# New staging layout for the mixing and output-projection weights, with earlier prefetch of expert 0's weight slabs

A Trainium2 kernel in raw Bass, reviewed for correctness before it was run.

## The reference

~~~python
import jax, jax.numpy as jnp
from jax import lax
import numpy as np
D_MODEL = 1024
BATCH = 1
SEQ = 512
DEPTH = 1
HEAD_DIM = 64
NSA_HEADS = 8
NSA_KV_GROUPS = 2
FOX_HEADS = 8
ROT_DIM = HEAD_DIM // 4
ROPE_THETA = 500000.0
CMP_BLOCK = 32
CMP_STRIDE = 16
SEL_BLOCK = 64
N_SEL = 8
WINDOW = 512
Q_BLOCK = 128
N_EXPERTS = 32
TOP_K = 4
D_FF = D_MODEL
SWIGLU_ALPHA = 1.702
SWIGLU_LIMIT = 7.0
MOE_BLOCK = 128
NORM_EPS = 1e-6
NEG = -1e30
FORCE_BONUS = 1e4
NSA_Q = NSA_HEADS * HEAD_DIM
NSA_KV = NSA_KV_GROUPS * HEAD_DIM
NSA_GATE = NSA_HEADS * 3
FOX_W = FOX_HEADS * HEAD_DIM
IN_SIZES = [NSA_Q, NSA_KV, NSA_KV, NSA_KV, NSA_KV, NSA_KV, NSA_KV, NSA_GATE, FOX_W, FOX_W, FOX_W, FOX_HEADS, D_MODEL, D_MODEL]
IN_COLS = sum(IN_SIZES)
IN_SPLITS = [int(v) for v in np.cumsum(IN_SIZES)[:-1]]
kernel_name = 'hybrid_nsa_fox_moe_block'
def rms_norm(x, g):
    xf = x.astype(jnp.float32)
    y = xf * lax.rsqrt(jnp.mean(xf * xf, axis=-1, keepdims=True) + NORM_EPS)
    return (y * g.astype(jnp.float32)).astype(x.dtype)
def masked_softmax(logits, mask):
    l = jnp.where(mask, logits.astype(jnp.float32), NEG)
    return jnp.where(mask, jax.nn.softmax(l, axis=-1), 0.0)
def partial_rope(x, positions):
    freqs = ROPE_THETA ** (-jnp.arange(0, ROT_DIM, 2, dtype=jnp.float32) / ROT_DIM)
    ang = positions.astype(jnp.float32)[..., None] * freqs
    cos, sin = jnp.cos(ang)[:, :, None, :], jnp.sin(ang)[:, :, None, :]
    xr = x[..., :ROT_DIM].astype(jnp.float32)
    x1, x2 = xr[..., :ROT_DIM // 2], xr[..., ROT_DIM // 2:]
    rot = jnp.concatenate([x1 * cos - x2 * sin, x2 * cos + x1 * sin], axis=-1)
    return jnp.concatenate([rot.astype(x.dtype), x[..., ROT_DIM:]], axis=-1)
def compress_blocks(kv, pos_emb, w1, w2):
    B, S, G, DH = kv.shape
    n_c = (S - CMP_BLOCK) // CMP_STRIDE + 1
    idx = np.arange(n_c)[:, None] * CMP_STRIDE + np.arange(CMP_BLOCK)[None, :]
    blk = kv[:, idx] + pos_emb[None, None, :, None, :]
    blk = jnp.moveaxis(blk, 3, 2).reshape(B, n_c, G, CMP_BLOCK * DH)
    return jax.nn.gelu(blk @ w1) @ w2
def nsa_mixer(q, k_c, v_c, k_s, v_s, k_w, v_w, gate_logits, positions, cmp_pos_emb, cmp_w1, cmp_w2):
    B, S = q.shape[:2]
    G, HPG, DH = NSA_KV_GROUPS, NSA_HEADS // NSA_KV_GROUPS, HEAD_DIM
    scale = DH ** -0.5
    n_q = S // Q_BLOCK
    q = q.reshape(B, S, NSA_HEADS, DH)
    k_c, v_c, k_s, v_s, k_w, v_w = [a.reshape(B, S, G, DH) for a in (k_c, v_c, k_s, v_s, k_w, v_w)]
    t = jnp.arange(S)
    kcmp = compress_blocks(k_c, cmp_pos_emb[0], cmp_w1[0], cmp_w2[0])
    vcmp = compress_blocks(v_c, cmp_pos_emb[1], cmp_w1[1], cmp_w2[1])
    n_c = kcmp.shape[1]
    cmp_end = jnp.arange(n_c) * CMP_STRIDE + CMP_BLOCK - 1
    cmp_mask = cmp_end[None, :] <= t[:, None]
    qg = q.reshape(B, S, G, HPG, DH)
    logits = jnp.einsum('bsghd,bcgd->bghsc', qg, kcmp) * scale
    p_cmp = masked_softmax(logits, cmp_mask)
    o_c = jnp.einsum('bghsc,bcgd->bsghd', p_cmp.astype(vcmp.dtype), vcmp).reshape(B, S, NSA_HEADS, DH)
    n_sb = S // SEL_BLOCK
    n_sel = min(N_SEL, n_sb)
    ci = np.arange(n_c)[:, None] * CMP_STRIDE
    sj = np.arange(n_sb)[None, :] * SEL_BLOCK
    overlap = jnp.asarray(((ci < sj + SEL_BLOCK) & (ci + CMP_BLOCK > sj)).astype(np.float32))
    imp = jnp.einsum('bghsc,cj->bgsj', p_cmp, overlap)
    blk_id = jnp.arange(n_sb)[None, :]
    cur = (t // SEL_BLOCK)[:, None]
    valid = blk_id * SEL_BLOCK <= t[:, None]
    forced = (blk_id == 0) | (blk_id == cur) | (blk_id == cur - 1)
    score = jnp.where(forced, imp + FORCE_BONUS, jnp.where(valid, imp, NEG))
    _, sel_idx = lax.top_k(score, n_sel)
    q_r = partial_rope(q, positions).reshape(B, S, G, HPG, DH)
    k_s = partial_rope(k_s, positions)
    k_w = partial_rope(k_w, positions)
    q_blk = jnp.moveaxis(q_r.reshape(B, n_q, Q_BLOCK, G, HPG, DH), 1, 0)
    ks_blk = k_s.reshape(B, n_sb, SEL_BLOCK, G, DH).transpose(0, 3, 1, 2, 4)
    vs_blk = v_s.reshape(B, n_sb, SEL_BLOCK, G, DH).transpose(0, 3, 1, 2, 4)
    idx_blk = jnp.moveaxis(sel_idx.reshape(B, G, n_q, Q_BLOCK, n_sel), 2, 0)
    bi = jnp.arange(B)[:, None, None, None]
    gi = jnp.arange(G)[None, :, None, None]
    def sel_step(args):
        qb, ib, i = args
        tq = i * Q_BLOCK + jnp.arange(Q_BLOCK)
        kg = ks_blk[bi, gi, ib]
        vg = vs_blk[bi, gi, ib]
        lg = jnp.einsum('bqghd,bgqnkd->bgqhnk', qb, kg) * scale
        kpos = ib[..., None] * SEL_BLOCK + jnp.arange(SEL_BLOCK)
        mask = (kpos <= tq[:, None, None])[:, :, :, None].reshape(B, G, Q_BLOCK, 1, n_sel * SEL_BLOCK)
        p = masked_softmax(lg.reshape(B, G, Q_BLOCK, HPG, n_sel * SEL_BLOCK), mask)
        p = p.reshape(B, G, Q_BLOCK, HPG, n_sel, SEL_BLOCK).astype(vg.dtype)
        return jnp.einsum('bgqhnk,bgqnkd->bqghd', p, vg)
    o_s = lax.map(sel_step, (q_blk, idx_blk, jnp.arange(n_q)))
    o_s = jnp.moveaxis(o_s, 0, 1).reshape(B, S, NSA_HEADS, DH)
    kw_pad = jnp.pad(k_w, ((0, 0), (WINDOW, 0), (0, 0), (0, 0)))
    vw_pad = jnp.pad(v_w, ((0, 0), (WINDOW, 0), (0, 0), (0, 0)))
    def win_step(args):
        qb, i = args
        start = i * Q_BLOCK
        kb = lax.dynamic_slice_in_dim(kw_pad, start, WINDOW + Q_BLOCK, axis=1)
        vb = lax.dynamic_slice_in_dim(vw_pad, start, WINDOW + Q_BLOCK, axis=1)
        kpos = start - WINDOW + jnp.arange(WINDOW + Q_BLOCK)
        tq = start + jnp.arange(Q_BLOCK)
        mask = (kpos[None, :] <= tq[:, None]) & (kpos[None, :] > tq[:, None] - WINDOW) & (kpos[None, :] >= 0)
        lg = jnp.einsum('bqghd,bkgd->bgqhk', qb, kb) * scale
        p = masked_softmax(lg, mask[:, None, :]).astype(vb.dtype)
        return jnp.einsum('bgqhk,bkgd->bqghd', p, vb)
    o_w = lax.map(win_step, (q_blk, jnp.arange(n_q)))
    o_w = jnp.moveaxis(o_w, 0, 1).reshape(B, S, NSA_HEADS, DH)
    g = jax.nn.sigmoid(gate_logits.reshape(B, S, NSA_HEADS, 3)).astype(q.dtype)
    o = g[..., 0:1] * o_c + g[..., 1:2] * o_s + g[..., 2:3] * o_w
    return o.reshape(B, S, NSA_HEADS * DH)
def fox_mixer(q, k, v, f_logit, f_bias):
    B, S = q.shape[:2]
    H, DH = FOX_HEADS, HEAD_DIM
    scale = DH ** -0.5
    n_q = S // Q_BLOCK
    q, k, v = [a.reshape(B, S, H, DH) for a in (q, k, v)]
    log_f = jax.nn.log_sigmoid(f_logit.astype(jnp.float32) + f_bias.astype(jnp.float32))
    c = lax.cumsum(log_f, axis=1).transpose(0, 2, 1)
    q_blk = jnp.moveaxis(q.reshape(B, n_q, Q_BLOCK, H, DH), 1, 0)
    c_blk = jnp.moveaxis(c.reshape(B, H, n_q, Q_BLOCK), 2, 0)
    kpos = jnp.arange(S)
    def step(args):
        qb, cq, i = args
        tq = i * Q_BLOCK + jnp.arange(Q_BLOCK)
        lg = jnp.einsum('bqhd,bshd->bhqs', qb, k).astype(jnp.float32) * scale + (cq[..., None] - c[:, :, None, :])
        p = masked_softmax(lg, kpos[None, :] <= tq[:, None]).astype(v.dtype)
        return jnp.einsum('bhqs,bshd->bqhd', p, v)
    o = lax.map(step, (q_blk, c_blk, jnp.arange(n_q)))
    return jnp.moveaxis(o, 0, 1).reshape(B, S, H * DH)
def moe(h, router_w, router_b, w1, b1, w2, b2):
    B, S, D = h.shape
    T = B * S
    xt = h.reshape(T, D)
    logits = (xt @ router_w + router_b).astype(jnp.float32)
    top_v, top_i = lax.top_k(logits, TOP_K)
    gate = jax.nn.softmax(top_v, axis=-1)
    A = T * TOP_K
    flat_e = top_i.reshape(A)
    flat_tok = jnp.repeat(jnp.arange(T, dtype=jnp.int32), TOP_K)
    flat_w = gate.reshape(A)
    order = jnp.argsort(flat_e, stable=True)
    se, stok, sw = flat_e[order], flat_tok[order], flat_w[order]
    counts = jnp.zeros((N_EXPERTS,), jnp.int32).at[flat_e].add(1)
    padded = (counts + MOE_BLOCK - 1) // MOE_BLOCK * MOE_BLOCK
    start = jnp.cumsum(counts) - counts
    pend = jnp.cumsum(padded)
    pstart = pend - padded
    dest = pstart[se] + jnp.arange(A, dtype=jnp.int32) - start[se]
    nb = -(-A // MOE_BLOCK) + N_EXPERTS
    buf_tok = jnp.full((nb * MOE_BLOCK,), T, jnp.int32).at[dest].set(stok)
    buf_w = jnp.zeros((nb * MOE_BLOCK,), jnp.float32).at[dest].set(sw)
    blk_e = jnp.minimum(jnp.searchsorted(pend, jnp.arange(nb, dtype=jnp.int32) * MOE_BLOCK, side='right'), N_EXPERTS - 1)
    xin = jnp.concatenate([xt, jnp.zeros((1, D), xt.dtype)], axis=0)[buf_tok].reshape(nb, MOE_BLOCK, D)
    def expert_block(args):
        xb, e = args
        hc = xb @ w1[e] + b1[e]
        gt = jnp.minimum(hc[:, :D_FF], SWIGLU_LIMIT)
        up = jnp.clip(hc[:, D_FF:], -SWIGLU_LIMIT, SWIGLU_LIMIT)
        glu = gt * jax.nn.sigmoid(SWIGLU_ALPHA * gt)
        return ((up + 1.0) * glu) @ w2[e] + b2[e]
    y = lax.map(expert_block, (xin, blk_e)).reshape(nb * MOE_BLOCK, D)
    y = y * buf_w[:, None].astype(y.dtype)
    out = jnp.zeros((T + 1, D), y.dtype).at[buf_tok].add(y)[:T]
    return out.reshape(B, S, D)
def setup_inputs(seed: int = 0) -> dict:
    key = jax.random.key(seed)
    ks = jax.random.split(key, 20)
    L, D, E, F = DEPTH, D_MODEL, N_EXPERTS, D_FF
    nrm = lambda k, shape: jax.random.normal(k, shape, jnp.float32)
    return {
        'x': nrm(ks[0], (BATCH, SEQ, D)),
        'positions': jax.random.randint(ks[1], (BATCH, 1), 0, 1024, jnp.int32) + jnp.arange(SEQ, dtype=jnp.int32)[None, :],
        'norm1_g': 1.0 + 0.02 * nrm(ks[2], (L, D)),
        'w_in': nrm(ks[3], (L, D, IN_COLS)) * D ** -0.5,
        'cmp_pos_emb': 0.1 * nrm(ks[4], (L, 2, CMP_BLOCK, HEAD_DIM)),
        'cmp_w1': nrm(ks[5], (L, 2, CMP_BLOCK * HEAD_DIM, HEAD_DIM)) * (CMP_BLOCK * HEAD_DIM) ** -0.5,
        'cmp_w2': nrm(ks[6], (L, 2, HEAD_DIM, HEAD_DIM)) * HEAD_DIM ** -0.5,
        'fox_f_bias': 2.0 + 0.5 * nrm(ks[7], (L, FOX_HEADS)),
        'w_proj_nsa': nrm(ks[8], (L, NSA_Q, D)) * NSA_Q ** -0.5,
        'w_proj_fox': nrm(ks[9], (L, FOX_W, D)) * FOX_W ** -0.5,
        'w_out': nrm(ks[10], (L, D, D)) * D ** -0.5,
        'norm2_g': 1.0 + 0.02 * nrm(ks[11], (L, D)),
        'router_w': nrm(ks[12], (L, D, E)) * D ** -0.5,
        'router_b': 0.01 * nrm(ks[13], (L, E)),
        'expert_w1': nrm(ks[14], (L, E, D, 2 * F)) * D ** -0.5,
        'expert_b1': 0.01 * nrm(ks[15], (L, E, 2 * F)),
        'expert_w2': nrm(ks[16], (L, E, F, D)) * F ** -0.5,
        'expert_b2': 0.01 * nrm(ks[17], (L, E, D)),
        'norm_f_g': 1.0 + 0.02 * nrm(ks[18], (D,)),
    }
def reference(x, positions, norm1_g, w_in, cmp_pos_emb, cmp_w1, cmp_w2, fox_f_bias, w_proj_nsa, w_proj_fox, w_out, norm2_g, router_w, router_b, expert_w1, expert_b1, expert_w2, expert_b2, norm_f_g):
    for l in range(DEPTH):
        h = rms_norm(x, norm1_g[l])
        (nq, nkc, nvc, nks, nvs, nkw, nvw, ngate, fq, fk, fv, ff, gate_nsa, gate_fox) = jnp.split(h @ w_in[l], IN_SPLITS, axis=-1)
        o_nsa = nsa_mixer(nq, nkc, nvc, nks, nvs, nkw, nvw, ngate, positions, cmp_pos_emb[l], cmp_w1[l], cmp_w2[l])
        o_fox = fox_mixer(fq, fk, fv, ff, fox_f_bias[l])
        mixed = jax.nn.sigmoid(gate_nsa) * (o_nsa @ w_proj_nsa[l]) + jax.nn.sigmoid(gate_fox) * (o_fox @ w_proj_fox[l])
        x = x + mixed @ w_out[l]
        x = x + moe(rms_norm(x, norm2_g[l]), router_w[l], router_b[l], expert_w1[l], expert_b1[l], expert_w2[l], expert_b2[l])
    return rms_norm(x, norm_f_g)
_drawn_inputs = setup_inputs
def setup_inputs(seed=0):
    import zlib
    import numpy as np
    out = dict(_drawn_inputs(seed))
    spreads = {}
    factors = {'expert_b1': 8.0, 'expert_b2': 8.0, 'norm_f_g': 2.908}
    for name, (base, spread) in spreads.items():
        noise = np.random.default_rng([zlib.crc32(name.encode()), seed]).standard_normal(out[name].shape)
        drawn = base * np.exp(spread * noise) if base else spread * noise
        out[name] = __import__('jax').numpy.asarray(drawn.astype(out[name].dtype))
    for name, factor in factors.items():
        out[name] = (out[name] * factor).astype(out[name].dtype)
    return out
~~~

## The kernel before

This version passed the check below.

Parts that the change does not touch are left out, as marked.

~~~python
from contextlib import ExitStack
import numpy as np
import concourse.bass as bass
from concourse import mybir
F32 = mybir.dt.float32
BF16 = mybir.dt.bfloat16
F16 = mybir.dt.float16
I32 = mybir.dt.int32
ALU = mybir.AluOpType
ACT = mybir.ActivationFunctionType
AX = mybir.AxisListType
P = 128
S = 512
D = 1024
NT = S // P
NK = D // P
DH = 64
NH = 8
G = 2
HPG = NH // G
CB, CS = 32, 16
NC = (S - CB) // CS + 1
ROT = DH // 4
E = 32
TOPK = 4
F = D
TG = 32
NG = 3
CAP = NG * TG
MAX_EXTRA = (TOPK * S - 1) // (CAP + 1)
NX = 24
EPS = 1e-6
UNPLACED = 1024.0
PIECE = 2048.0
HOT_PARTS = ((0, 4), (4, 16), (16, E))
NEG = -1e30
SCALE = DH ** -0.5
ALPHA, LIMIT = 1.702, 7.0
SIZES = [NH * DH] + [G * DH] * 6 + [NH * 3] + [NH * DH] * 3 + [NH, D, D]
(C_Q, C_KC, C_VC, C_KS, C_VS, C_KW, C_VW, C_GATE, C_FQ, C_FK, C_FV, C_FF, C_GN, C_GF) = [
    int(v) for v in np.cumsum([0] + SIZES[:-1])]
N_SMALL = C_FQ - C_KC + NH
N_VW = P + NH * 3 + NH
NCP = 32
P_OFF = {3: 0, 2: 512, 0: 896, 1: 1024}
P_LEN = 1280
PT_OFF = {0: 0, 1: 4, 3: 7, 2: 8}
PT_FILLS = [[(0, 0), (0, 1), (0, 2), (0, 3)], [(1, 1), (1, 2), (1, 3), (3, 3)], [(2, 2), (2, 3)]]
SCORE_ORDER = [(1, 1), (0, 3), (1, 3), (0, 0), (0, 2), (1, 0), (1, 2), (0, 1)]
MAGIC = 1.5 * 2.0 ** 23
TWO_PI = 2 * np.pi
# ... lines 52 to 66 left out
PAIRS = NH // 2
PRE = (["hT%d" % c for c in range(NK)] + ["kc", "vc", "ks", "kw", "vs", "vw0", "vw1", "gn0", "gf0", "swks", "swkw",
       "ffT", "gn1", "gf1", "hkv", "cq", "gn2", "gf2", "kcmp", "vcmp", "q", "gn3", "gf3", "swq"])
BANKS = 8
SHARED, O_BANK, W0, W1 = 2, 5, 6, 7
NSA_BODY = [("cmp", W1), ("q", W0), ("gn", W1), ("pc", W0), ("swq", W0), ("gf", W0)]
NSA_LAST = [("cmp", W1), ("fq", W0), ("fk", W1), ("pc", W0), ("fv", W0)]
FOX_BODY = [("fq", W0), ("fk", W1), ("fv", W0)]
FOX_LAST = [("gn", W0), ("gf", W1)]
GATES_PRE = NK - PAIRS
class Fills:
    def __init__(self, start, names, i=0):
        self.bank = dict(names)
        self.at = {}
        self.per = {W0: 0, W1: 0}
        for n, b in names:
            self.at[n] = start[b] + self.per[b]
            self.per[b] += 1
        self.i = i
    def __call__(self, name):
        b = self.bank[name]
        return b, self.at[name] + self.i * self.per[b]
class PreFills:
    def __call__(self, name):
# ... lines 91 to 94 left out
N_NSA = {b: sum(n % BANKS == b for n in range(len(PRE))) for b in (W0, W1)}
N_NSA_LAST = later(N_NSA, NSA_BODY, PAIRS - 1)
N_FOX = later(N_NSA_LAST, NSA_LAST, 1)
N_FOX_LAST = later(N_FOX, FOX_BODY, PAIRS - 1)
N_WORK = later(N_FOX_LAST, FOX_LAST, 1)
DVE_NSA = 27
DVE_FOX = 9
def hybrid_block(nc, x, positions, norm1_g, w_in, cmp_pos_emb, cmp_w1, cmp_w2, fox_f_bias, w_proj_nsa,
                 w_proj_fox, w_out, norm2_g, router_w, router_b, expert_w1, expert_b1, expert_w2,
                 expert_b2, norm_f_g, rope_freqs, out):
    with ExitStack() as ctx:
        def sb(name, shape, dt=F32):
            return ctx.enter_context(nc.sbuf_tensor(name, shape, dt))
        def sem(name):
            return ctx.enter_context(nc.semaphore(name))
        x_v = x[0].rearrange("(t p) d -> p t d", p=P)
        w_in_v = w_in[0].rearrange("(c p) n -> p c n", p=P)
        w_out_v = w_out[0].rearrange("(c p) n -> p c n", p=P)
        out_v = out[0].rearrange("(t p) d -> p t d", p=P)
        decay_d = nc.dram_tensor("decay", (2, NH, S), F32, kind="Internal").ap()
        ring = sb("ring", [P, 12, 2048])
        stage = ring[:, 6:12, :].rearrange("p a b -> p (a b)")
        ring_f = ring[:, 0:6, :].rearrange("p a b -> p (a b)")
        w_gate = [[ring_f[:, 1024 * (2 * b + n):1024 * (2 * b + n + 1)].rearrange("p (c n) -> p c n", c=NK)
                   for n in range(2)] for b in range(2)]
        gate_raw = ring_f[:, 4096:4096 + NK * 2 * S].rearrange("p (c n s) -> p c n s", c=NK, n=2)
        def staged(at, *dims):
            n = int(np.prod(dims))
            v = stage[:, at:at + n]
            return v.rearrange("p (a b) -> p a b", a=dims[0]) if len(dims) == 2 else v.rearrange(
                "p (a b c) -> p a b c", a=dims[0], b=dims[1])
        w_small = staged(0, NK, N_SMALL)
        o1 = NK * N_SMALL
        w_q = staged(o1, NK, P)
        o2 = o1 + NK * P
        w_c1 = staged(o2, 2, 16, DH)
        w_c2 = staged(o2 + 2 * 16 * DH, 2, DH)
        pos_c = staged(o2 + 2 * 16 * DH + 2 * DH, 2, 16)
        w_fox = staged(0, 3, NK, P)
        xs = sb("xs", [P, NT, D])
        hT = sb("hT", [P, NK, S])
# ... lines 136 to 183 left out
        c_query = lf[:, 1, :, :]
        hid = pcT[:, 0:3 * G * NC].rearrange("p (m g c) -> p m g c", m=3, g=G)
        hbias = sb("hbias", [P, 1])
        freq = sb("freq", [P, 1])
        ang = oT_nsa[:, :, :]
        ps = ctx.enter_context(nc.psum_tensor("ps", [P, 8, 512], F32))
        o_bank = ps[:, O_BANK, :]
        def work(b):
            return ps[:, b, :]
        def scores(h, t):
            bank, at = {3: (3 * h, 0), 2: (3 * h + 1, 0), 0: (3 * h + 1, 384), 1: (SHARED, 2 * P * h)}[t]
            return ps[:, bank, at:at + P * (t + 1)]
        def turned_at(h, k):
            return ps[:, SHARED, 2 * P * h:2 * P * (h + 1)] if k == 2 else ps[:, 3 * h + k, :]
        rows_loaded = [sem("rows_loaded%d" % t) for t in range(NT)]
        small_loaded = sem("small_loaded")
        pos_loaded = sem("pos_loaded")
        w_kv_loaded = sem("w_kv_loaded")
        w_small_loaded = sem("w_small_loaded")
        w_cmp_loaded = sem("w_cmp_loaded")
        w_q_loaded = sem("w_q_loaded")
        w_gate_loaded = [sem("w_gate_loaded%d" % b) for b in range(2)]
        w_fqk_loaded = sem("w_fqk_loaded")
        w_fv_loaded = sem("w_fv_loaded")
        decay_stored = sem("decay_stored")
        decay_rows = sem("decay_rows")
        consts = sem("consts")
        act_step = sem("act_step")
        dve_step = sem("dve_step")
        pool_step = sem("pool_step")
        pe_took, pool_took, dve_took = sem("pe_took"), sem("pool_took"), sem("dve_took")
        squares = sem("squares")
        root = sem("root")
        power = sem("power")
        mean_sq = sem("mean_sq")
        x_normed = sem("x_normed")
        work_full = [sem("work_full%d" % b) for b in range(BANKS)]
        work_free = [sem("work_free%d" % b) for b in range(BANKS)]
        angles = sem("angles")
        sines = sem("sines")
        raw_k_ready = sem("raw_k_ready")
        pool_rope = sem("pool_rope")
        rope_done = sem("rope_done")
        arg_ready = sem("arg_ready")
        func_ready = sem("func_ready")
        lf_ready = sem("lf_ready")
        decay_ready = sem("decay_ready")
        hid_ready = sem("hid_ready")
        cmp_ready = sem("cmp_ready")
        q_ready = sem("q_ready")
        scores_ready = sem("scores_ready")
        normed_lo = sem("normed_lo")
        max_ready = sem("max_ready")
        probs_ready = sem("probs_ready")
        turned_ready = sem("turned_ready")
        weights_ready = sem("weights_ready")
        normed = sem("normed")
        pT_ready = sem("pT_ready")
        pT_free = sem("pT_free")
        cmp_shifted = sem("cmp_shifted")
        cmp_exp = sem("cmp_exp")
        cmp_weighted = sem("cmp_weighted")
        cmp_masked = sem("cmp_masked")
        pT_hi_ready = sem("pT_hi_ready")
        decay_of_ready = sem("decay_of_ready")
        o_free = sem("o_free")
        fox_qk_ready = sem("fox_qk_ready")
        fox_v_ready = sem("fox_v_ready")
        table_d = nc.dram_tensor("table", (S + 1, D), F32, kind="Internal").ap()
        x2_d = nc.dram_tensor("x2", (S + 1 + CAP, D), F32, kind="Internal").ap()
        w_mix = [{"pn": staged(3072 * (b + 1) + 2048, PAIRS, P), "pf": staged(3072 * (b + 1) + 2560, PAIRS, P)}
                 for b in range(2)]
        w_o = [stage[:, at:at + D] for at in (9728, 10752, 3072, 4096, 6144, 7168, 0, 1024)]
        hT_f = hT[:, :, :].rearrange("p a s -> p (a s)")
        b_raw = [ring_f[0:E, 0:2 * F], hT_f[0:E, 0:D]]
        b_mid = [ring_f[0:E, 2 * F:3 * F].bitcast(BF16), hT_f[0:E, D:D + D // 2].bitcast(BF16)]
        qk_f = qk[:, :, :].rearrange("p a s -> p (a s)")
        gate_sig = [qk[:, 2 * b:2 * b + 2, :] for b in range(2)]
        bias = pT_f[0:3 * E, 1024:1024 + 3 * D // 2].bitcast(BF16)
        b_cols = (slice(0, 2 * F), slice(2 * F, 3 * F))
        pick = pT_f[0:3 * E, 0:E * TG // 2].bitcast(BF16).rearrange("p (e m) -> p e m", e=E)
        pick_up, pick_down = (pT_f[0:3 * E, 512 + TG * n:512 + TG * (n + 1)].bitcast(BF16)
                              .rearrange("p (b m) -> p b m", b=2) for n in range(2))
        xn2 = hT_f.rearrange("p (t d) -> p t d", t=NT)
        x2T = [oT_fox[:, b, :].rearrange("p (c m) -> p c m", c=4) for b in range(2)]
        junk = oT_nsa[:, 0, :]
        one_hot = qk_f[:, 0:E * CAP // 2].bitcast(F16).rearrange("p (e s) -> p e s", e=E)
        w_r = v_sel[:, :, :].rearrange("p a b -> p (a b)")[:, 0:NK * E].rearrange("p (c e) -> p c e", c=NK)
        rt = [kk[:, g, :].rearrange("p (a t e) -> p a t e", a=4, t=NT) for kk in (kT_sel_all, kT_win_all) for g in range(G)]
        logit, over, tied, run, chosen_at, expd = (rt[n // 4][:, n % 4] for n in range(6))
        chosen = chosen_at.rearrange("p t e -> p (t e)").bitcast(F16)[:, 0:NT * E].rearrange("p (t e) -> p t e", t=NT)
        hot, prod, placed_at = (rt[2][:, n] for n in range(3))
        value = v_sel[:, :, :].rearrange("p a b -> p (a b)")[:, NK * E:2 * NK * E].bitcast(F16).rearrange(
            "p (t e v) -> p t e v", t=NT, v=4)
        no_value = rt[3][:, 3].rearrange("p t e -> p (t e)")[:, 0:2 * E].bitcast(F16)
        slot_no = rt[3][:, 2].rearrange("p t e -> p (t e)")[:, 0:CAP]
        r_bias, one_e = (rt[3][:, 0, n, :] for n in range(2))
        cum, many, one_row, count = (rt[3][:, 1, n, :] for n in range(4))
        earlier, ones = (v_win[:, n, :].bitcast(F16)[:, 0:P] for n in range(2))
        small2 = v_win[:, 2, :]
        top8 = small2[:, 0:32].rearrange("p (t m) -> p t m", t=NT)
        ov_at, ov_row, ov_pad, ov_split = (small2[:, 32 + 4 * n:36 + 4 * n] for n in range(4))
        now_gate, pad_of = small2[:, 48:50], small2[0:CAP, 50:51]
        ss2, rs2, tmp3, tmp4, n_over, r_sum = (small2[:, 96 + 4 * n:100 + 4 * n] for n in range(6))
        minus_half = rt[3][:, 0, 3, 20:21]
        ss_half = rt[3][:, 0, 3, 8:8 + 2 * NT]
        g2 = small2[:, 120:128]
        idx = v_win[:, 3, :].bitcast(I32)
        idx_x, idx_half, idx_quarter = (idx[:, E * n:E * n + E] for n in range(3))
        now_x, now_half, now_quarter = ([idx[:, 3 * E + 2 * n + b:3 * E + 2 * n + b + 1] for b in range(2)] for n in range(3))
        half_of, quarter_of = v_win[:, 3, 108:109], v_win[:, 3, 109:110]
        extra = v_fox[0:1, 3, :].bitcast(I32)
        row_of, row_pad = v_fox[0:CAP, 0, 0:2 * E].rearrange("p (v e) -> p v e", v=2), v_fox[0:CAP, 0, 2 * E:3 * E]
        gate_y = v_fox[:, 1, 0:2 * E].rearrange("p (n e) -> p n e", n=2)
        split = v_fox[0:CAP, 2, :].rearrange("p (e v) -> p e v", v=4)
        zero_sb = hT_f[0:CAP, 3 * D:4 * D]
        ov = [mix_f[:, 1024 * n:1024 * n + NX * E].rearrange("p (o e) -> p o e", o=NX) for n in range(2)]
        ov_o, ov_e, ov_s = (cmp_neg[:, :, :, :].rearrange("p a b c -> p (a b c)")[:, NX * n:NX * n + NX] for n in range(3))
        def halves(v):
            return [v[:, 1024 * n:1024 * n + 1024] for n in range(v.shape[1] // 1024)]
        oTn_f = oT_nsa[:, :, :].rearrange("p a s -> p (a s)")
        oTf_f = oT_fox[:, :, :].rearrange("p a s -> p (a s)")
        xg = halves(oTn_f)
        xT = [v[:, 0:NK * CAP].rearrange("p (c m) -> p c m", c=NK) for v in halves(oTf_f)]
        gT = [v[:, 0:2 * NG * P].rearrange("p (g m) -> p g m", g=2 * NG) for v in halves(hT_f[:, 0:2048])]
        yb = [v[:, 0:768] for v in halves(hT_f[:, 2048:4096])]
        gt_b, up_b, sg_b, act_b = (v[:, 0:NG * 256].rearrange("p (g n) -> p g n", g=NG) for v in halves(mix_f))
        y_in = [ring[:, 2 * t:2 * t + 2, :].rearrange("p a b -> p (a b)").rearrange("p (k d) -> p k d", k=TOPK)
                for t in range(NT)]
        gf_b = xs[:, 0, :]
        hc_g, hc_u = ps[:, 0:NG, 0:256], ps[:, 0:NG, 256:512]
        y_ps = ps[:, 4:6, :].rearrange("p a b -> p (a b)")[:, 0:768]
        x2_half = x2_d.rearrange("a (h d) -> (a h) d", h=2)
        x2_quarter = x2_d.rearrange("a (h d) -> (a h) d", h=4)
        def turned_x2(u, c, end):
            return ps[:, 5 if u == 2 * NT - 1 and c >= 2 else u, c * P:end * P]
        def routed(t, n):
            return ps[:, 2 * t, n * E:(n + 1) * E]
        def table_of(e, end):
            return ps[0:CAP, 0 if end <= HOT_PARTS[0][1] else 1, 4 * e:4 * end].rearrange("p (e v) -> p e v", v=4)
        def late_of(e, end):
            return ps[0:CAP, 5, 3 * e:3 * end].rearrange("p (e v) -> p e v", v=3)
        b_up = mask[:, :]
        def up_slab(c, j):
            return ring[:, c, :].rearrange("p (n j m) -> p n j m", n=2, j=4)[:, :, j, :]
        w_mix_loaded = [sem("w_mix_loaded%d" % b) for b in range(2)]
        w_o_loaded = sem("w_o_loaded")
        b_loaded = sem("b_loaded")
        router_loaded = sem("router_loaded")
        mix_full = sem("mix_full")
        mix_sig = sem("mix_sig")
        mix_free = sem("mix_free")
        mix_used = sem("mix_used")
        out_full = sem("out_full")
        x2_ready = sem("x2_ready")
        rs2_ready = sem("rs2_ready")
# ... lines 340 to 392 left out
        pick_down_ready = sem("pick_down_ready")
        ov_pick = sem("ov_pick")
        b_up_ready = sem("b_up_ready")
        block = ctx.enter_context(nc.Block())
        @block.sync
        def _(sp):
            for t in range(NT):
                sp.dma_start(xs[:, t, :], x_v[:, t, :]).then_inc(rows_loaded[t], 16)
            sp.dma_start(w_small[:, :, 0:2 * P], w_in_v[:, :, C_KC:C_KC + 2 * P]).then_inc(w_kv_loaded, 16)
            sp.dma_start(g1[:, :], norm1_g[0].rearrange("(c p) -> p c", p=P), allow_slow_non_contiguous=True).then_inc(small_loaded, 16)
            sp.dma_start(w_small[:, :, 2 * P:C_FQ - C_KC], w_in_v[:, :, C_KC + 2 * P:C_FQ]).then_inc(w_small_loaded, 16)
            sp.dma_start(w_small[:, :, C_FQ - C_KC:], w_in_v[:, :, C_FF:C_GN]).then_inc(w_small_loaded, 16)
            sp.dma_start(f_bias[:, :], fox_f_bias[0:1, :].partition_broadcast(P)).then_inc(pos_loaded, 16)
            for g in range(G):
                sp.dma_start(freq[DH * g:DH * (g + 1), :], rope_freqs[:, :]).then_inc(pos_loaded, 16)
            sp.dma_start(pos_i, positions[0:1, :].partition_broadcast(P)).then_inc(pos_loaded, 16)
            for j in range(2):
                sp.dma_start(w_c1[:, j, :, :], cmp_w1[0, j].rearrange("(l p) h -> p l h", p=P)).then_inc(w_cmp_loaded, 16)
                sp.dma_start(w_c2[DH * j:DH * (j + 1), j, :], cmp_w2[0, j]).then_inc(w_cmp_loaded, 16)
                sp.dma_start(pos_c[:, j, :], cmp_pos_emb[0, j].rearrange("(l two) d -> (two d) l", two=2),
                             allow_slow_non_contiguous=True)\
                  .then_inc(w_cmp_loaded, 16)
            def load_q(i):
                for a in range(G):
                    sp.dma_start(w_q[:, :, a * DH:(a + 1) * DH],
                                 w_in_v[:, :, bass.ds(C_Q + a * HPG * DH + i * DH, DH)]).then_inc(w_q_loaded, 16)
            def load_gate(c, b):
                for n, at in enumerate((C_GN, C_GF)):
                    sp.dma_start(w_gate[b][n], w_in_v[:, :, bass.ds(at + P * c, P)]).then_inc(w_gate_loaded[b], 16)
            load_gate(0, 0)
            load_q(0)
            load_gate(1, 1)
            for c in range(2, GATES_PRE + 1):
                b, n = PreFills()("gf%d" % (c - 2))
                sp.wait_ge(work_full[b], n + 1)
                load_gate(c, c % 2)
            b, n = PreFills()("q")
            sp.wait_ge(work_full[b], n + 1)
            load_q(1)
            b, n = PreFills()("gf3")
            sp.wait_ge(work_full[b], n + 1)
            load_gate(NK - 1, 1)
            with sp.Fori(0, PAIRS - 2) as i:
                b, n = Fills(N_NSA, NSA_BODY, i)("q")
                sp.wait_ge(work_full[b], n + 1)
                load_q(i + 2)
                b, n = Fills(N_NSA, NSA_BODY, i)("gf")
                sp.wait_ge(work_full[b], n + 1)
                load_gate(i + GATES_PRE + 1, 0)
            def load_fox(j, part):
                at = (C_FQ, C_FK, C_FV)[part]
                sp.dma_start(w_fox[:, part, :, :], w_in_v[:, :, bass.ds(at + P * j, P)])\
                  .then_inc(w_fv_loaded if part == 2 else w_fqk_loaded, 16)
            def load_decay(j):
                for h in range(2):
                    sp.dma_start(decay_k[h], decay_d[1, bass.ds(2 * j + h, 1), :].partition_broadcast(P)).then_inc(decay_rows, 16)
            for part in range(3):
                load_fox(0, part)
            sp.wait_ge(decay_ready, 1)
            sp.dma_start(decay_d[1], decay[:, 1, :]).then_inc(decay_stored, 16)
            sp.wait_ge(decay_stored, 16)
            load_decay(0)
            def next_fox(fills, j):
                for part, name in enumerate(("fq", "fk", "fv")):
                    b, n = fills(name)
                    sp.wait_ge(work_full[b], n + 1)
                    load_fox(j, part)
            next_fox(Fills(N_NSA_LAST, NSA_LAST), 1)
            sp.wait_ge(decay_of_ready, 1)
            load_decay(1)
            for k in range(6):
                sp.dma_start(w_o[k], w_out_v[:, k, :]).then_inc(w_o_loaded, 16)
            sp.dma_start(w_r, router_w[0].rearrange("(c p) e -> p c e", p=P)).then_inc(router_loaded, 16)
            sp.dma_start(b_raw[0], expert_b1[0]).then_inc(b_loaded, 16)
            with sp.Fori(0, PAIRS - 2) as j:
                next_fox(Fills(N_FOX, FOX_BODY, j), j + 2)
                sp.wait_ge(decay_of_ready, j + 2)
                load_decay(j + 2)
            b, n = Fills(N_FOX, FOX_BODY, PAIRS - 2)("fv")
            sp.wait_ge(work_full[b], n + 1)
            for k in range(6, NK):
                sp.dma_start(w_o[k], w_out_v[:, k, :]).then_inc(w_o_loaded, 16)
            sp.wait_ge(decay_rows, 32 * PAIRS)
            def load_mix(c, b):
                w, s = w_mix[b], w_mix_loaded[b]
                for a in range(G):
                    src = w_proj_nsa[0].rearrange("(a i d) n -> a d i n", a=G, d=DH)[a]
                    sp.dma_start(w["pn"][a * DH:(a + 1) * DH, :, :], src[:, :, bass.ds(P * c, P)]).then_inc(s, 16)
                src = w_proj_fox[0].rearrange("(k p) n -> p k n", p=P)
                sp.dma_start(w["pf"][:, :, :], src[:, :, bass.ds(P * c, P)]).then_inc(s, 16)
            for b in range(2):
                load_mix(b, b)
            b, n = Fills(N_FOX_LAST, FOX_LAST)("gf")
            sp.wait_ge(work_full[b], n + 1)
            sp.dma_start(b_raw[1], expert_b2[0]).then_inc(b_loaded, 16)
            with sp.Fori(0, NK // 2 - 1) as i:
                for b in range(2):
                    sp.wait_ge(mix_full, 2 * i + b + 1)
                    load_mix(2 * i + b + 2, b)
            sp.wait_ge(consts2, 5)
            sp.dma_start(g2, norm2_g[0].rearrange("(c p) -> p c", p=P), allow_slow_non_contiguous=True)\
              .then_inc(router_loaded, 16)
            sp.dma_start(r_bias, router_b[0:1, :].partition_broadcast(P)).then_inc(router_loaded, 16)
            sp.dma_start(table_d[S:S + 1, :], zero_sb[0:1, :]).then_inc(table_stored, 16)
            sp.dma_start(x2_d[S + 1:, :], zero_sb).then_inc(x2_stored, 16)
            def load_slab(e, c):
                if c < NK:
                    src = expert_w1[0].rearrange("e (c p) n -> e p c n", p=P)
                    src = src[bass.ds(e, 1), :, c, :] if not isinstance(e, int) else src[e:e + 1, :, c, :]
                    src = src.rearrange("e p n -> (e p) n")
                    dst = ring[:, c, :]
                else:
                    src = expert_w2[0].rearrange("e (s k p) n -> e p s k n", p=P, k=2)
                    src = src[bass.ds(e, 1), :, c - NK, :, :] if not isinstance(e, int) else src[e:e + 1, :, c - NK, :, :]
                    src = src.rearrange("e p k n -> (e p) k n")
                    dst = ring[:, c, :].rearrange("p (k n) -> p k n", k=2)
                sp.dma_start(dst, src).then_inc(slab_loaded[c], 16)
            def store_table(t):
                sp.wait_ge(x_normed, NT + t + 1)
                sp.dma_start(table_d[t * P:(t + 1) * P, :], xn2[:, t, :]).then_inc(table_stored, 16)
            def store_x2(t):
                sp.wait_ge(x2_ready, 2 * t + 2)
                sp.dma_start(x2_d[1 + t * P:1 + (t + 1) * P, :], xs[:, t, :]).then_inc(x2_stored, 16)
            sp.wait_ge(bias_ready, 4)
            for c in range(2):
                load_slab(0, c)
            sp.wait_ge(mix_sig, NK)
            for c in range(2, 6):
                load_slab(0, c)
            for t in range(NT - 1):
                store_x2(t)
                store_table(t)
            store_table(NT - 1)
            for c in range(6, NK):
                load_slab(0, c)
            sp.wait_ge(xg_loaded[0], 16)
            store_x2(NT - 1)
            for c in range(NK, 12):
                load_slab(0, c)
            def load_w1(e):
                for c in range(NK):
                    sp.wait_ge(w1_used, NK * (e - 1) + c + 1)
                    load_slab(e, c)
            def load_w2(e):
                for s in range(4):
                    sp.wait_ge(w2_used, 4 * (e - 1) + s + 1)
                    load_slab(e, NK + s)
            load_w1(1)
            with sp.Fori(1, E - 1) as e:
                load_w1(e + 1)
                load_w2(e)
            load_w2(E - 1)
            sp.wait_ge(x2_stored, 16 * (NT + 1))
            sp.dma_start(gf_b, norm_f_g.unsqueeze(0).partition_broadcast(P)).then_inc(pos_loaded, 16)
            sp.wait_ge(extra_ready, 1)
            total = sp.value_load(extra[0:1, NX:NX + 1], min_val=0, max_val=MAX_EXTRA)
            with sp.Fori(0, MAX_EXTRA) as o:
                with sp.If(total > o):
                    e = sp.value_load(extra[0:1, bass.ds(o, 1)], min_val=0, max_val=E - 1)
                    sp.wait_ge(w2_used, 4 * E)
                    sp.wait_ge(ov_act, 2 * o + 2)
                    sp.sem_inc(sp_took, 1)
                    for c in range(NK):
                        src = expert_w1[0].rearrange("e (c p) n -> e p c n", p=P)[bass.ds(e, 1), :, c, :]
                        sp.dma_start(ring[:, c, :], src.rearrange("e p n -> (e p) n")).then_inc(ov_w, 16)
                    for c in range(4):
                        src = expert_w2[0].rearrange("e (s k p) n -> e p s k n", p=P, k=2)[bass.ds(e, 1), :, c, :, :]
                        sp.dma_start(ring[:, NK + c, :].rearrange("p (k n) -> p k n", k=2),
                                     src.rearrange("e p k n -> (e p) k n")).then_inc(ov_w, 16)
                    sp.wait_ge(ov_y, 32 * o + 32)
                    sp.sem_inc(sp_took, 1)
            for b in range(2):
                sp.wait_ge(y_stored[b], 32 * E // 2)
            for t in range(NT):
                sp.dma_start(y_in[t][:, 0, :], x2_d[1 + t * P:1 + (t + 1) * P, :]).then_inc(rows_loaded[t], 16)
            for t in range(NT):
                sp.wait_ge(result, t + 1)
                sp.dma_start(out_v[:, t, :], y_in[t][:, 1, :]).then_inc(stored, 16)
            sp.wait_ge(stored, 16 * NT)
        @block.gpsimd
        def _(pool):
            step = Steps(pool, pool_step)
            def take(semaphore, value):
                pool.wait_ge(semaphore, value)
                pool.sem_inc(pool_took, 1)
            step.link(pool.memset(ident[:, :], 0.0))
            pool.affine_select(out=ident[:, :], in_=ident[:, :], compare_op=ALU.not_equal, fill=1.0, base=0,
                               pattern=[[-1, P]], channel_multiplier=1).then_inc(consts, 1)
            step.link(pool.memset(hbias[:, :], -0.5))
            step.link(pool.memset(mask[:, :], 0.0))
            tri = mask[:, S - P:S]
            pool.affine_select(out=tri, in_=tri, compare_op=ALU.is_ge, fill=NEG, base=0,
                               pattern=[[-1, P]], channel_multiplier=1).then_inc(consts, 1)
            step.link(pool.memset(swap[:, :], 0.0))
            half = ROT // 2
            for g in range(G):
                lo, hi = (swap[:, DH * g + half * k:DH * g + half * (k + 1)] for k in range(2))
                step.link(pool.affine_select(out=lo, in_=lo, compare_op=ALU.not_equal, fill=-1.0,
                                             base=-half - DH * g, pattern=[[-1, half]], channel_multiplier=1))
                ins = pool.affine_select(out=hi, in_=hi, compare_op=ALU.not_equal, fill=1.0,
                                         base=-DH * g, pattern=[[-1, half]], channel_multiplier=1)
                if g:
                    ins.then_inc(consts, 1)
                else:
                    step.link(ins)
            for t in range(NT):
                pool.wait_ge(mean_sq, t + 1)
                pool.tensor_tensor(tmp1[:, t:t + 1], ss1[:, t:t + 1], hbias[:, :], ALU.pow).then_inc(power, 1)
# ... lines 601 to 762 left out
        def _(act):
            def evacuated(fills, name, ops):
                b, n = fills(name)
                act.wait_ge(work_full[b], n + 1)
                for out_ap, at, *scale in ops:
                    src = at(work(b))
                    last = act.activation(out_ap, src, ACT.Copy, scale=scale[0] if scale else 1.0)
                last.then_inc(work_free[b], 1)
# ... lines 771 to 999 left out
        def _(pe):
# ... lines 1001 to 1018 left out
            def first_hT(c):
                pe.wait_ge(work_free[c], 1)
                return hT[:, c, :]
            def small(at, n):
                return lambda c: w_small[:, c, at - C_KC:at - C_KC + n]
            pe.wait_ge(w_kv_loaded, 16)
            for name, at in (("kc", C_KC), ("vc", C_VC), ("ks", C_KS), ("kw", C_KW)):
                if name == "ks":
                    pe.wait_ge(w_small_loaded, 32)
                w, full = bank(pre, name)
                matmuls(w, small(at, P), first_hT if name == "kc" else lambda c: hT[:, c, :], NK).then_inc(full, 1)
            for name, src, n, tiles in (("vs", small(C_VS, P), P, range(NT)), ("vw0", small(C_VW, N_VW), N_VW, (0, 1)),
                                        ("vw1", small(C_VW, N_VW), N_VW, (2, 3))):
# ... lines 1032 to 1110 left out
            def valued(u, v, first, last):
                for n, kt in enumerate((0, 1, 3, 2)):
                    if n < 2:
                        pe.wait_ge(pT_hi_ready, 2 * u + n + 1)
                    if kt != 3:
                        pe.wait_ge(pT_ready, 3 * u + kt + 1)
                    at = PT_OFF[kt] * P
                    for h in range(2):
                        ins = pe.matmul(o_bank[h * DH:(h + 1) * DH, kt * P:S], v[:, kt, h * DH:(h + 1) * DH],
                                        pT[:, h, at:at + S - kt * P], start=(first and n == 0), stop=(last and n == 3))
                ins.then_inc(pT_free, 1)
            for b in range(BANKS):
# ... lines 1123 to 1235 left out
            with pe.Fori(0, NK // 2) as i:
                for b in range(2):
                    w = w_mix[b]
                    pe.wait_ge(w_mix_loaded[b], 48 * i + 48)
                    pe.wait_ge(mix_free, 2 * i + b + 1)
                    matmuls(ps[:, 4 * b + 2, :], lambda c: w["pn"][:, c, :], lambda c: oT_nsa[:, c, :], PAIRS)
                    matmuls(ps[:, 4 * b + 3, :], lambda c: w["pf"][:, c, :], lambda c: oT_fox[:, c, :], PAIRS)\
                        .then_inc(mix_full, 1)
            pe.wait_ge(mix_free, 2 + NK)
            pe.wait_ge(mix_used, 2 + NK)
            pe.wait_ge(w_o_loaded, 16 * NK)
            def turn_x2(u):
                t, n = u // 2, u % 2
# ... lines 1249 to 1291 left out
            def spread_rows(bank_, first, n, rows):
                for at in range(2):
                    for q in range(4):
                        g = q // 2 if at == 0 else 2
                        ins = pe.matmul(ps[TG * q:TG * q + TG, bank_, first + at * n:first + (at + 1) * n],
                                        ident[0:CAP, TG * g:TG * g + TG], rows, start=True, stop=True, tile_position=(0, TG * q))
                return ins
            for u in range(2 * NT):
                t, n = u // 2, u % 2
                for k in range(NK):
                    ins = pe.matmul(ps[:, u, :], mixT[:, k, t * P:(t + 1) * P], w_o[k][:, n * 512:(n + 1) * 512],
                                    start=(k == 0), stop=(k == NK - 1))
                    if k == NK - 1:
                        ins.then_inc(out_full, 1)
                    if u and k == 1:
                        turn_x2(u - 1)
# ... lines 1308 to 1346 left out
            def down(b, loaded, used):
# ... lines 1348 to 1354 left out
                for c in range(NK):
# ... lines 1356 to 1358 left out
                    for q in range(4):
                        at = h * D + (q % 2) * 512
                        pe.matmul(ps[TG * q:TG * q + TG, 4, :], gT[b][:, 2 * (q // 2) + h, TG * j:TG * j + TG],
                                  ring[:, NK + j, at:at + 512], start=False, stop=(c == NK - 1), tile_position=(0, TG * q))
                    for q in range(4):
                        at = h * D + q * 256
                        ins = pe.matmul(ps[TG * q:TG * q + TG, 5, 0:256], gT[b][:, 4 + h, TG * j:TG * j + TG],
                                        ring[:, NK + j, at:at + 256], start=False, stop=(c == NK - 1),
                                        tile_position=(0, TG * q))
                    if h:
# ... lines 1369 to 1451 left out
        def _(dve):
# ... lines 1453 to 1666 left out
            for c in range(NK):
                b = c % 2
                take(mix_sig, c + 1)
                dve.wait_ge(mix_full, c + 1)
                dve.tensor_tensor(gate_sig[b], gate_sig[b], ps[:, 4 * b + 2:4 * b + 4, :], ALU.mult).then_inc(mix_free, 1)
                dve.wait_ge(mix_free, c + 3)
# ... lines 1673 to 1677 left out
            def add_x(u):
                t, n = u // 2, u % 2
                dve.wait_ge(out_full, u + 1)
                sl = xs[:, t, n * 512:(n + 1) * 512]
                dve.tensor_tensor(sl, sl, ps[:, u, :], ALU.add).then_inc(x2_ready, 1)
# ... lines 1683 to 1790 left out
            def after_first():
                dve.wait_ge(table_full, NT + 4)
                at = [ps[:, 4, E * n:E * (n + 1)] for n in range(4)]
                slot_rows(idx_half, idx_quarter, at[0], at[2], idx_ready)
                for n in range(2):
                    dve.tensor_copy(gate_y[:, n, :], at[2 * n + 1]).then_inc(idx_ready, 1)
            def count_extra():
                step.link(dve.tensor_scalar(many, count, float(CAP), None, ALU.is_gt))
# ... lines 1799 to 1935 left out
_INS = ["x", "positions", "norm1_g", "w_in", "cmp_pos_emb", "cmp_w1", "cmp_w2", "fox_f_bias", "w_proj_nsa",
        "w_proj_fox", "w_out", "norm2_g", "router_w", "router_b", "expert_w1", "expert_b1", "expert_w2",
        "expert_b2", "norm_f_g"]
def kernel(**inputs):
# ... lines 1940 to 1944 left out
    freqs[:ROT, 0] = np.tile(500000.0 ** (-np.arange(0, ROT, 2) / ROT), 2).astype(np.float32)
    arrays["rope_freqs"] = freqs
    args = [nc.dram_tensor("in_" + n, a.shape, mybir.dt.from_np(a.dtype), kind="ExternalInput").ap()
            for n, a in arrays.items()]
    out = nc.dram_tensor("out_0", (1, S, D), F32, kind="ExternalOutput").ap()
# ... lines 1950 to 1953 left out
~~~

## The change

The change lays out the staging half of `ring` along slab boundaries. Both mixing-weight buffers sit in slab 6, slab 7 stays empty after the FoX weights, and the eight `w_o` pieces fill slabs 8 to 11. All of `w_o` can then be loaded in one early batch. Expert 0's slabs 6 and 7 can start once the mixing matmuls end, and slab 8 once the output projection ends, rather than after the last table store.

~~~diff
--- before.py
+++ after.py
@@ -250,11 +250,10 @@
         fox_qk_ready = sem("fox_qk_ready")
         fox_v_ready = sem("fox_v_ready")
         table_d = nc.dram_tensor("table", (S + 1, D), F32, kind="Internal").ap()
         x2_d = nc.dram_tensor("x2", (S + 1 + CAP, D), F32, kind="Internal").ap()
-        w_mix = [{"pn": staged(3072 * (b + 1) + 2048, PAIRS, P), "pf": staged(3072 * (b + 1) + 2560, PAIRS, P)}
-                 for b in range(2)]
-        w_o = [stage[:, at:at + D] for at in (9728, 10752, 3072, 4096, 6144, 7168, 0, 1024)]
+        w_mix = [{"pn": staged(1024 * b, PAIRS, P), "pf": staged(1024 * b + 512, PAIRS, P)} for b in range(2)]
+        w_o = [stage[:, 4096 + D * k:4096 + D * (k + 1)] for k in range(NK)]
         hT_f = hT[:, :, :].rearrange("p a s -> p (a s)")
         b_raw = [ring_f[0:E, 0:2 * F], hT_f[0:E, 0:D]]
         b_mid = [ring_f[0:E, 2 * F:3 * F].bitcast(BF16), hT_f[0:E, D:D + D // 2].bitcast(BF16)]
         qk_f = qk[:, :, :].rearrange("p a s -> p (a s)")
@@ -459,9 +458,9 @@
                     load_fox(j, part)
             next_fox(Fills(N_NSA_LAST, NSA_LAST), 1)
             sp.wait_ge(decay_of_ready, 1)
             load_decay(1)
-            for k in range(6):
+            for k in range(NK):
                 sp.dma_start(w_o[k], w_out_v[:, k, :]).then_inc(w_o_loaded, 16)
             sp.dma_start(w_r, router_w[0].rearrange("(c p) e -> p c e", p=P)).then_inc(router_loaded, 16)
             sp.dma_start(b_raw[0], expert_b1[0]).then_inc(b_loaded, 16)
             with sp.Fori(0, PAIRS - 2) as j:
@@ -469,10 +468,8 @@
                 sp.wait_ge(decay_of_ready, j + 2)
                 load_decay(j + 2)
             b, n = Fills(N_FOX, FOX_BODY, PAIRS - 2)("fv")
             sp.wait_ge(work_full[b], n + 1)
-            for k in range(6, NK):
-                sp.dma_start(w_o[k], w_out_v[:, k, :]).then_inc(w_o_loaded, 16)
             sp.wait_ge(decay_rows, 32 * PAIRS)
             def load_mix(c, b):
                 w, s = w_mix[b], w_mix_loaded[b]
                 for a in range(G):
@@ -518,17 +515,20 @@
                 load_slab(0, c)
             sp.wait_ge(mix_sig, NK)
             for c in range(2, 6):
                 load_slab(0, c)
+            sp.wait_ge(mix_full, NK)
+            for c in range(6, NK):
+                load_slab(0, c)
             for t in range(NT - 1):
                 store_x2(t)
                 store_table(t)
+            sp.wait_ge(out_full, 2 * NT)
+            load_slab(0, NK)
             store_table(NT - 1)
-            for c in range(6, NK):
-                load_slab(0, c)
             sp.wait_ge(xg_loaded[0], 16)
             store_x2(NT - 1)
-            for c in range(NK, 12):
+            for c in range(NK + 1, 12):
                 load_slab(0, c)
             def load_w1(e):
                 for c in range(NK):
                     sp.wait_ge(w1_used, NK * (e - 1) + c + 1)
~~~

## The check

The check is the build for the chip, then a run in the instruction-level simulator with its race detector on. The run must end, and the outputs must be finite and agree with the reference within bounds. The ways it can end:

A. it passes
B. a data race: two accesses to the same memory (SBUF, PSUM or DRAM) that nothing orders, a PSUM bank conflict among them
C. a semaphore race: a wait that different increments can meet, or an increment or clear that is not ordered with a wait and can change what the wait sees
D. deadlock or hang: instructions wait on each other for ever, whether the build finds the cycle, the simulator stops, or the run times out
E. NaN or inf turns up in an output or on the way
F. wrong values: finite, but they differ from the reference by more than the check allows
G. a read of memory that was never written or still holds another tile's data, or an access out of bounds
H. the build refuses the kernel: no space, an operand or instruction that the hardware rules do not allow, or a check of the builder such as low-precision accumulation
I. the chip stops the program with an error

## The review, before the run

**Layout.** `stage` is `ring[:, 6:12, :]`, 12288 floats per partition, with slab c starting at 2048·(c−6).
- New `w_mix`: b=0 takes [0,1024) and b=1 takes [1024,2048), all in slab 6.
- New `w_o[k]`: [4096+1024k, 5120+1024k). The last ends at exactly 12288, so it stays in bounds, two pieces to a slab in 8 to 11.
- The sets are disjoint, and `w_fox` [0,3072) does not touch `w_o`.

**Early `w_o` load over older weights.** This is the place that deserves the least trust. `w_small` is [0,6400), `w_q` [6400,7424), `w_c1` [7424,9472), `w_c2` [9472,9600) and `pos_c` [9600,9632). The early batch now also covers [5120,6144), [8192,9728) and [11776,12288), which the old early batch left alone.
- Before it, SP runs `next_fox(Fills(N_NSA_LAST, NSA_LAST), 1)`, which waits for the fq, fk and fv fills of the last NSA step.
- The names in `PRE` (hkv, kcmp, vcmp, the projections) and the last `q` of `NSA_BODY` precede those fills in PE order. PE has therefore finished with all five tensors, and their load DMAs were waited on earlier.
- A hidden view in an old gap, such as `decay_k`, would break this. The gaps look like layout leftovers, though: 9728 is the first multiple of 128 past `pos_c`, and 9216 is the end of three 3072-float blocks. Every visible use of `stage` is accounted for.

**`w_mix` over `w_fox`.** The buffers now overlap FoX parts 0 and 1. The kept wait on `Fills(N_FOX, FOX_BODY, PAIRS - 2)("fv")` is for trip 2, the last of three. fv follows fq and fk in PE order, so every `w_fox` read is done before `load_mix(0, 0)`.

**`w_mix` reuse.** Reloads still wait `mix_full >= 2*i + b + 1`. PE increments `mix_full` once per c on the last `pf` matmul, after the `pn` matmuls, so 8 in all.

**Slabs 6 and 7.** `sp.wait_ge(mix_full, NK)` waits for 8, so every mixing read of slab 6 has finished. PE took `w_mix_loaded` before those reads, which orders the last mixing DMA too. Slab 7 last held w_fox part 2, released by the final fv, and no `w_o` piece remains there.

**Slab 8.** It holds `w_o[0]` and `w_o[1]`, which are read for every u. PE increments `out_full` at `k == NK - 1` for each of 8 values of u, and SP waits for `2 * NT` = 8. The last read is done.

**Slabs 9 to 11.** These are issued later in SP order, so the same wait covers them.

**Slabs 0 to 5.** Their guards, `bias_ready` and `mix_sig`, are unchanged.

**Semaphore counts.** `w_o_loaded` still gets 8×16, matching PE's `16 * NK`. Each `slab_loaded[c]` gets one load for expert 0: c 0–1, 2–5, 6–7, 8, then 9–11. In the code shown, `mix_full` and `out_full` each have one incrementer, PE, and SP only adds a wait.

**Deadlock.** PE's output projection needs `w_o`, and its loads are issued well before the new waits. `mix_full` at 8 precedes the first `x2_ready`, which SP awaits next anyway. `out_full` at 8 is implied by the `x_normed` wait in `store_table(NT - 1)`, which follows. Stores for t = 0 to 2 are issued before the `out_full` wait. The gather behind `xg_loaded[0]` still gets its last table store before SP waits for it. No cycle appears.

**Other points.** Shapes are unchanged: `w_mix` entries are [P,4,128] and `w_o` pieces [P,1024]. PSUM use, dtypes and arithmetic are untouched. Every `w_o` and `w_mix` read still follows its load wait, so no read of unwritten memory appears.

Chances: A 91, B 4, C 1, D 1, E 0.5, F 1, G 1, H 0.5, I 0.

Forecast: A.

## The result

The version passed the check. It also gave the right result on a Trainium2 chip.

## An earlier try

An earlier version of this change failed with a data race:

~~~text
RaceCondition: Single-core race (core 0)
WRITE(ring) without proper synchronization with prior op READ(ring) which is PE instruction #1079, but this WRITE is only synchronized with PE instructions through #1078. The current op is SDMA packets on HWDGE queue of SP (qSPDynamicHW) engines 0,1,2,3,4,5,6,7,8,9,10,11,12,13,14,15 (#108 on engine 0).
Prior Instruction I-2630 :  PE Matmult wait:S[mix_free]>=R[PE_tmp_2627] out=[dt.float32@ps_set+1024:[[4096, 128], [1, 512]]] in=[dt.float32@oT_nsa_set:[[2048, 128], [1, 512]], dt.float32@ring_set+12288:[[24576, 128], [1, 128]]] start_tensor_calc=True stop_tensor_calc=False tile_size=(128, 128) tile_position=(0, 0) 
Current Instruction I-277 :  SP DMACopy out=[dt.float32@ring_set+12288:[[24576, 128], [1, 2048]]] in=[dt.float32@in_expert_w1_set+1572864:[[2048, 128], [1, 2048]]] queue=qSPDynamicHW mode=Copy oob_is_err=True cce_op=AluOpType.bypass single_packet=False ant_dge_precooked=True  update:S[slab_loaded6]+=16
~~~

From that version to this one:

~~~diff
--- before.py
+++ after.py
@@ -508,19 +508,22 @@
                 sp.wait_ge(x_normed, NT + t + 1)
                 sp.dma_start(table_d[t * P:(t + 1) * P, :], xn2[:, t, :]).then_inc(table_stored, 16)
             def store_x2(t):
                 sp.wait_ge(x2_ready, 2 * t + 2)
                 sp.dma_start(x2_d[1 + t * P:1 + (t + 1) * P, :], xs[:, t, :]).then_inc(x2_stored, 16)
             sp.wait_ge(bias_ready, 4)
             for c in range(2):
                 load_slab(0, c)
             sp.wait_ge(mix_sig, NK)
-            for c in range(2, NK):
+            for c in range(2, 6):
+                load_slab(0, c)
+            sp.wait_ge(mix_full, NK)
+            for c in range(6, NK):
                 load_slab(0, c)
             for t in range(NT - 1):
                 store_x2(t)
                 store_table(t)
             sp.wait_ge(out_full, 2 * NT)
             load_slab(0, NK)
             store_table(NT - 1)
             sp.wait_ge(xg_loaded[0], 16)
             store_x2(NT - 1)
~~~

## Which parts matter

Each of these was run through the same check:

- the change without its part at lines 473 to 474 (from `for k in range(6, NK):`) of the kernel before: passed the check
- the change without its part at lines 522 to 522 (from `for t in range(NT - 1):`) of the kernel before: deadlocked ("DeadlockException: Deadlock detected! / simulate(): machine quiescent with 43 timeline(s) still parked — deadlock: /   core 0 I-1502: parked on SemWait { wait: SyncWait { sync_type: semaphore, id: 225, ant_name: Some("gt_ready"), wait_mode: sem_ge_imm, wait_value: Some(1), wait_reg: None }, receive_overhead_ns: 8 }")
- the change without its part at lines 525 to 530 (from `store_table(NT - 1)`) of the kernel before: failed with a data race ("RaceCondition: Single-core race (core 0) / READ(ring) without proper synchronization with prior op WRITE(ring) that updates slab_loaded6 to 32, but this READ only waited on slab_loaded6 >= 16. The prior op is SDMA packets on HWDGE queue of SP (qSPDynamicHW) engines 0,1,2,3,4,5,6,7,8,9,10,11,12,13,14,15 (#117 on engine 0). / Prior Instruction I-294 :  SP DMACopy out=[dt.float32@ring_set+12288:[[24576, 128], [1, 2048]]] in=[dt.float32@in_expert_w1_set+1572864:[[2048, 128], [1, 2048]]] queue=qSPDynamicHW mode=Copy oob_is_err=True cce_op=AluOpType.bypass sin")

## Why

**Slabs 6 and 7: the decisive place.** `w_mix` now fills slab 6 exactly: `staged(1024 * b, PAIRS, P)` and `staged(1024 * b + 512, PAIRS, P)` cover floats 0 to 2047 of `stage`. The expert 0 load of slab 6 is therefore a write over operands that PE reads in every mixing trip.

What orders it is `sp.wait_ge(mix_full, NK)`. PE adds one to `mix_full` per c, on the last `pf` matmul, over 4 trips of 2, so 8 means all mixing reads are done.

The earlier try lacked only this wait and loaded slabs 2 to 7 after `mix_sig`. It failed with a data race. The write is at `ring_set+12288`, which is 6·2048, the start of slab 6. The prior read is a matmul at the same address with output `ps_set+1024`, bank 2, so it reads the first piece of `w_mix[0]["pn"]`. The tool says the write was ordered with PE only through #1078, and that read was #1079.

The shown DVE code suggests why `mix_sig` is too weak: it takes `mix_sig` and also waits for `mix_full` with the same c + 1.

**Each slab loaded once.** Two runs with a part left out bear on this.
- Without the added lines before the store loop, no expert 0 load of slabs 6 and 7 remains. In SP order come the expert 0 loads, then `load_w1(1)`, whose c = 6 step waits for `w1_used` at 7. PE's use of slab 6 comes before that count can arise, and slab 6 would be filled only behind it. That chain is inferred, since PE's slab waits are left out above. The run deadlocked with 43 timelines parked, the one printed on `gt_ready`.
- Without the later part, the old loop stays and slabs 6 and 7 are loaded twice. The tool reports a read that "only waited on slab_loaded6 >= 16" while a write takes it to 32.

So moving the loads is safe only when both halves of the move are made.

**`w_mix` over `w_fox`.** `w_mix[0]` and `w_mix[1]` lie exactly on FoX parts 0 and 1. The kept wait on `Fills(N_FOX, FOX_BODY, PAIRS - 2)("fv")` orders them: it names the last of three trips, and fv follows fq and fk. That wait used to protect `w_o[6]` and `w_o[7]`. Deleting it together with their loop would have exposed the FoX reads (not run).

**Slab 8.** It holds `w_o[0]` and `w_o[1]`, read for each of 8 values of u. `sp.wait_ge(out_full, 2 * NT)` waits for the eighth `k == NK - 1` matmul. A count of 7 would leave the reads of u = 7 open (not run). Slabs 9 to 11 come later in SP order.

**All of `w_o` early.** Its floats 4096 to 12287 cover part of `w_small` and all of `w_q`, `w_c1`, `w_c2` and `pos_c`. The SP waits on the last NSA step's fq, fk and fv fills come before the batch, and the race detector accepted it. `w_o_loaded` reaches 8·16 = 128, which PE awaits.

Keeping the old loop for k = 6 and 7 also passed, although those pieces are then loaded twice. So this check does not need it dropped. Why it passed is not shown: the total would then be 160, and PE's wait for 128 would by itself no longer cover all ten loads, so this run is no ground for keeping the loop.

**Not settled.** No run isolates the `out_full` wait. No run removes the fv wait or shortens the wait before the early batch. Nothing shown measures whether the kernel is faster.

## On a chip

The version also gave the right result on a Trainium2 chip, but one right run does not prove every interleaving safe. The skill page "DMA: Bandwidth & Descriptors" says only the full completion count shows that data landed; by the code, `w_o_loaded` and `w_mix_loaded` are awaited at their full totals, 128 and 48 per round. Any gain in time from the earlier loads is left open, as nothing shown measures it.

## The review in hindsight

The forecast was right. The step that decided it was "`sp.wait_ge(mix_full, NK)` waits for 8, so every mixing read of slab 6 has finished", with the count taken from PE's one increment per c. The earlier try confirms that this wait carries the slab 6 load. The count of one expert 0 load per `slab_loaded[c]` was also sound: the run without the later half failed on exactly that, and the deadlock without the earlier half fits it.

No step of the review is shown wrong; only its emphasis differs from the runs. The review named the early `w_o` load as the place deserving least trust, while the runs that failed all concern slab 6 and the loads moved with it. It called the `mix_sig` guard of slabs 2 to 5 unchanged without saying that this guard, directly above, would not have served for slab 6. The shown DVE loop, which needs both `mix_sig` and `mix_full`, pointed to that difference.

On the early load it argued that the old gaps "look like layout leftovers". That was a guess about views in lines left out above, and it was marked as a risk. The passing run closes it for the check.

## What to carry to other kernels

When buffers are moved inside a shared region, rework which semaphore releases each part: a guard that was enough for the old tenant may count a different event than the new tenant's last read. Here `mix_sig` let the slab 6 load race with a mixing matmul, and a wait for `mix_full` at its final value cured it. When a load is moved earlier, check that it exists exactly once: leaving out one half of the move gave a deadlock, leaving out the other gave a race on a doubled semaphore count.
